# A change to a kernel

A Trainium2 kernel in raw Bass. Each change is traced through the code before it is run; then its result is given, and at the end why.

## The inputs

From the reference program:

~~~python
D_MODEL = 1024
BATCH = 1
SEQ = 512
DEPTH = 1
MEM_LEN = 256
RMS_EPS = 1e-6
RW_HEADS = 8
RW_HEAD_DIM = 64
RW_WIDTH = RW_HEADS * RW_HEAD_DIM
DECAY_LORA = 64
AAA_LORA = 64
LNX_EPS = 64e-5
L2_EPS = 1e-12
SW_HEADS = 8
SW_KV_HEADS = 2
SW_GROUP = SW_HEADS // SW_KV_HEADS
SW_HEAD_DIM = 64
SW_WIDTH = SW_HEADS * SW_HEAD_DIM
SW_KV_WIDTH = SW_KV_HEADS * SW_HEAD_DIM
WINDOW = 128
BLOCK = 128
ROPE_THETA = 10000.0
NEG_INF = -1e30
X_HEADS = 4
X_HEAD_DIM = 128
X_WIDTH = X_HEADS * X_HEAD_DIM
N_BRANCHES = 3
IN_SPLITS = (RW_WIDTH, RW_WIDTH, RW_WIDTH, DECAY_LORA, AAA_LORA, RW_WIDTH,
             SW_WIDTH, SW_KV_WIDTH, SW_KV_WIDTH, SW_WIDTH,
             X_WIDTH, X_WIDTH,
             N_BRANCHES * D_MODEL)
IN_WIDTH = sum(IN_SPLITS)
N_MEM = 256
A_HEADS = 8
HEAD_DIM = 64
A_WIDTH = A_HEADS * HEAD_DIM
IDX_HEADS = 4
IDX_DIM = 64
TOPK_MAX = 256
Q_BLOCK = 128
B_GROUPS = 8
B_WIDTH = D_MODEL - A_WIDTH
CONV_B_WIDTH = 31
MIX_WIDTH = A_WIDTH + B_WIDTH
D_FF = 2816
def setup_inputs(seed=0):
    out = dict(first_inputs(seed))
    for name, value in second_inputs(seed + 1).items():
        if name != "x":
            out[name + "_2"] = value
    return out
def setup_inputs(seed=0):
    import zlib
    import numpy as np
    out = dict(_drawn_inputs(seed))
    spreads = {}
    factors = {'mem_norm_g': 8.0,
     'w2': 3.443,
     'a0': 2.819,
     'k_k': 3.345,
     'lnx_g': 2.698,
     'lnx_b': 8.0,
     'q_norm_g': 8.0,
     'k_norm_g': 8.0,
     'sinks': 8.0,
     'xq_norm_g': 8.0,
     'xk_norm_g': 8.0,
     'norm_mix_g_2': 3.431,
     'conv_b_b_2': 3.574,
     'ln_b_g_2': 5.698,
     'ln_b_b_2': 7.142,
     'norm_cross_g_2': 8.0,
     'norm_mem_g_2': 8.0,
     'norm_ffn_g_2': 3.988,
     'ffn_conv_b_2': 6.032,
     'norm_final_g_2': 2.952}
    for name, (base, spread) in spreads.items():
        noise = np.random.default_rng([zlib.crc32(name.encode()), seed]).standard_normal(out[name].shape)
        drawn = base * np.exp(spread * noise) if base else spread * noise
        out[name] = __import__('jax').numpy.asarray(drawn.astype(out[name].dtype))
    for name, factor in factors.items():
        out[name] = (out[name] * factor).astype(out[name].dtype)
    return out
~~~

## The kernel

This version passes the check below. Parts that the changes do not touch are left out, as marked.

~~~python
import math
from contextlib import ExitStack
import numpy as np
import concourse.bass as bass
from concourse import mybir
P = 128
T = 512
NT = T // P
D = 1024
KD = D // P
M = 256
HD = 64
# ... lines 13 to 17 left out
SEL = NT - 1
RING = 4
PB = 8
MASKED = -1e30
TAKEN = -3.3e38
EXP_HALF = math.exp(-0.5)
LN_SHIFT = 30
# ... lines 25 to 42 left out
def constants():
# ... lines 44 to 48 left out
    row, col = i[:, None], i[None, :]
# ... lines 50 to 73 left out
    after = np.where(col > row, MASKED, 0.0)
# ... lines 75 to 80 left out
        self.sem, self.n = sem, 0
# ... lines 82 to 84 left out
def build(nc, xt, memt, mem2t, weights, cols_d, cst_d, wa2_d, pos_d, pos2_d, out_d):
# ... lines 86 to 90 left out
    ADD, SUB, MUL, MAX, MIN = ALU.add, ALU.subtract, ALU.mult, ALU.max, ALU.min
    with ExitStack() as ctx:
# ... lines 93 to 102 left out
        trig = sb("trig", [P, 2, T])
# ... lines 104 to 119 left out
        ya, yb, yc = take(4, T), take(4, T), take(4, T)
# ... lines 121 to 137 left out
        E = [xq[:, 0], xq[:, 1], xq[:, 2], xq[:, 3], km2[:, 0], km2[:, 1]]
# ... lines 139 to 179 left out
        pos2_raw = take(T)
        ang = take(2, T)
# ... lines 182 to 211 left out
        def col(name, i=0, n=1, of=cols):
            o, m = COLS[name]
            assert i + n <= m
            return of[:, o + i:o + i + n]
        def con(name, i=0, n=P):
            o, m = CST[name]
            return cst[:, o + i * n:o + (i + 1) * n]
# ... lines 219 to 222 left out
        cst_in, cols_in, wa2_in, pos_in, pos2_in, mem_in, mem2_in, out_done = (signal(n) for n in (
            "cst_in", "cols_in", "wa2_in", "pos_in", "pos2_in", "mem_in", "mem2_in", "out_done"))
# ... lines 225 to 230 left out
        halves, trig_ready = signal("halves"), signal("trig_ready")
# ... lines 232 to 234 left out
        lora_ready, decay_ready, exps_ready, head_done, rk_ready = (signal(n) for n in (
            "lora_ready", "decay_ready", "exps_ready", "head_done", "rk_ready"))
        th_ready, silu_done = signal("th_ready"), signal("silu_done")
# ... lines 238 to 244 left out
        merged_ready = signal("merged_ready")
# ... lines 246 to 260 left out
        sin_ready, decay_th, u_zero = (signal(n) for n in ("sin_ready", "decay_th", "u_zero"))
# ... lines 262 to 275 left out
        stage("attention fill", *[A8] * (4 + 4 + 8 + 4))
        QUARTERS = (("dve", 0), ("dve", 0), ("dve", 0), ("dve", 2 * KD))
        stage("gates", *[*QUARTERS, V4, V4] * len(GATES))
        GATE_SETS = len(GATES)
        GATE_PAIRS = 7 + 2 + 2
# ... lines 281 to 284 left out
        stage("w_out", *[("dve", 2 * KD)] * FAST)
# ... lines 286 to 302 left out
        def stage_groups(name, after):
            return groups[start[name]:start[after]]
        FILL1 = stage_groups("attention fill", "gates")
        CROSSKV = [(who, n or KD) for who, n in stage_groups("cross kv", "conv norm")]
        GATED = [("dve", 4), ("dve", 4), ("dve", 4), ("act", 2), ("dve", 4), ("dve", 4)] * GATE_SETS
        nblocks = sum(n for _, n in groups)
        assert nblocks == weights.shape[0] * PB, (nblocks, weights.shape)
        NPANEL = nblocks // PB
# ... lines 311 to 318 stand in the diff
        for q in range(GATE0, GATE0 + 24 * len(GATES), 48):
            for a, n in ((0, 8), (8, 4), (12, 8), (20, 4)):
# ... lines 321 to 336 left out
        for j in range(4):
            edges = [0, 2, 4, 6, 8, 10, 11] if j % 2 == 0 else [0, 1, 3, 5, 7, 9, 11]
            for a, b in zip(edges, edges[1:]):
                CHUNKS.append((j, a, b, len(source)))
# ... lines 341 to 343 left out
        for first in (GLU - 64, OUT2 + 32, OUT2 + 32 + 64):
            at = source.index(first)
            assert source[at:at + 64] == [*range(first, first + 64)]
            source[at:at + 64] = [first + KD * tile + b for tile in PAIRED for b in range(KD)]
        assert sorted(source) == [*range(nblocks)]
        panel_parts, panel_count = [], []
        for p in range(NPANEL):
            ids = source[p * PB:(p + 1) * PB]
            parts = [0] + [b for b in range(1, PB) if ids[b] != ids[b - 1] + 1 or ids[b] % PB == 0] + [PB]
            panel_parts.append([(a, b, ids[a] // PB, ids[a] % PB) for a, b in zip(parts, parts[1:])])
            panel_count.append(len(panel_parts[p]) + (panel_count[p - RING] if p >= RING else 0))
        last_user = []
        nb = 0
        for g, (_, n) in enumerate(groups):
            nb += n
            while len(last_user) < nb // PB:
                last_user.append((dense_done, g + 1))
# ... lines 361 to 373 left out
        FASTS = ("w_out", "cross q", "cross o")
        FIRST_SET = {"front sets": 0, "gates": 6, "gates a": 14, "w_out": 18, "cross q": 22, "cross o": 26}
# ... lines 376 to 393 left out
        def window_jobs():
            jobs = []
            for b in range(NT):
                k0 = max(b - 1, 0) * P
                nk = (b + 1) * P - k0
                for kv in range(2):
                    for u_ in range(2):
                        rows, pairs = slice(64 * u_, 64 * u_ + 64), slice(2 * kv, 2 * kv + 2)
                        score = [[(memq[rows, 2 * kv + i, tok(b)], skd[rows, kv, k0:k0 + nk])] for i in range(2)]
                        pv = [(lambda o, rows=rows: o[rows, 0:2 * P],
                               [(sv[:, k0 // P + s, kv * HD:kv * HD + HD], lambda pt, s=s: pt[:, 2 * s * P:2 * (s + 1) * P])
                                for s in range(nk // P)])]
                        mask = con("causal", 1) if b == 0 else con("band", 0, 2 * P)
                        head = COLS["sinks"][0] + 4 * kv + u_
                        jobs.append((nk, HD ** -0.5, score, mask, cols[:, head:head + 3:2], pv,
                                     lambda o, rows=rows: o[rows, 0:2 * P].rearrange("p (i t) -> p i t", i=2),
                                     yb[rows, pairs, tok(b)], yb[rows, pairs, tok(b)]))
            return jobs
        def memory_jobs():
            jobs = []
            for hd in range(4):
                for j in range(2):
                    score = [[(xq[:, hd, tok(2 * j + u_)], km[:, hd, :])] for u_ in range(2)]
                    pv = [(lambda o: o[:, 0:2 * P],
                           [(vm[:, s, tok(hd)], lambda pt, s=s: pt[:, 2 * s * P:2 * (s + 1) * P]) for s in range(2)])]
                    dst = yc[:, hd, tok(j, 2 * P)]
                    jobs.append((M, P ** -0.5, score, None, None, pv, lambda o: o[:, 0:2 * P], dst, dst))
            return jobs
        def sparse_jobs():
            jobs = []
            for b in range(NT):
                nk = (b + 1) * P
                mask = con("causal", 1) if b == 0 else sel[:, b - 1, 0:nk]
                n = 2 if b < 2 else 1
                for p0 in range(0, 4, n):
                    for u_ in range(2):
# ... lines 430 to 433 left out
                        jobs.append((nk, HD ** -0.5, score, mask, None, pv,
# ... lines 435 to 437 left out
        def cross_jobs():
            jobs = []
            for hd in range(4):
                for j in range(2):
# ... lines 442 to 445 left out
                    jobs.append((M, (2 * P) ** -0.5, score, None, None, pv,
# ... lines 447 to 455 left out
                j for j in (i - 4, i - 3) if paired_with(i - 4, first) and j < n]
        def taken_in(i, n, first):
# ... lines 458 to 465 stand in the diff
        POOL_TAPS = TAPS - 1 + SPLIT - 1
        def even_fills(i):
# ... lines 468 to 474 left out
        def _(pe):
# ... lines 476 to 660 left out
            def stream(list_of_srcs):
                for srcs in list_of_srcs:
                    yield from dense_pairs(srcs)
            def fill(work, pairs=1):
                for _ in range(pairs):
                    next(work, None)
            def finish(work):
                for _ in work:
                    pass
# ... lines 670 to 672 left out
            def dense_tokens_pairs(src, tiles, n=P, normed=False):
                o = dense_bank()
                w = [weight() for _ in range(KD)]
                for t in range(tiles):
                    for c in range(KD):
                        if normed and t == 0:
                            next_h()
                        last = mm(o[:, t * n:(t + 1) * n], src[:, c, tok(t)], w[c][:, 0:n], start=c == 0, stop=c == KD - 1)
                        if t == tiles - 1 and c == KD - 1:
                            end_group(last)
                        if c % 4 == 3:
                            yield
# ... lines 685 to 705 left out
            def norm_sums(ones, norms, tiles, n=T, first=0):
                for i in range(norms):
                    o = take_bank("a")
                    for c in range(tiles):
                        state["sq"] += 1
                        pe.wait_ge(sq_ready.sem, state["sq"])
                        s = slot(first + i * tiles + c)
                        last = mm(o[:, 0:n], ones, s[:, 0:n], start=c == 0, stop=c == tiles - 1)
                    a_done.inc(last)
            def norm_total():
                state["total"] += 1
                pe.wait_ge(total_ready.sem, state["total"])
                single("a", con("ones"), slot(0))
# ... lines 719 to 722 left out
            def attention(jobs, work=iter(()), fills=even_fills, inject={}, first=99):
                n = len(jobs)
                v_of = []
                v_of_jobs.append(v_of)
                def scores(js):
                    lists, lasts = [], []
                    for j in js:
                        nk, _, score, *_ = jobs[j]
                        v_of.append(state["v"])
                        o = take_bank("v")
                        lists.append([(o[:, u_ * nk:(u_ + 1) * nk], a, b, c == 0, c == len(parts) - 1)
# ... lines 734 to 738 left out
                def weighed(js):
                    lists, lasts = [], []
                    for j in js:
# ... lines 742 to 745 left out
                        lists.append([(view(o), vs, ps(pt), s == 0, s == len(parts) - 1)
# ... lines 747 to 751 left out
                for i in range(n + 3):
                    ready = weighed_in(i, n, first)
                    scores(scored_in(i, n, first))
                    fill(work, fills(i)[0])
                    if len(ready) == 2:
                        weighed(ready)
                    if 2 <= i <= n + 1:
# ... lines 759 to 764 left out
                        for s in range(nk // P):
                            for u_ in range(U):
                                last = nc.tensor.transpose(o[:, (U * s + u_) * P:(U * s + u_ + 1) * P],
                                                           pbuf[:, u_ * nk + s * P:u_ * nk + (s + 1) * P], con("ident"))
                        a_done.inc(last)
                    fill(work, fills(i)[1])
                    if len(ready) == 1:
                        weighed(ready)
                    fill(work, fills(i)[2])
                    for f in inject.get(i, ()):
                        f()
            hs = [h[:, c, :] for c in range(KD)]
# ... lines 777 to 790 left out
            single("a", con("ones"), mem_squares[:, 0, :], M)
            memory_keys(1)
            for n in range(4):
                for _ in dense_tokens_pairs(memg, 2, normed=n == 0):
# ... lines 795 to 797 left out
            work = plain_sets("front sets", 6)
            fill(work, 7 + 2)
            norm_sums(con("ones"), 2, 1, M)
            fill(work)
            norm_sums(con("ones"), 2, 1, M, first=2)
            fill(work, 4 + 7 + 2)
            norm_sums(con("ones"), 2, 1)
# ... lines 805 to 818 stand in the diff
            dense(h)
            work = stream([hs] * 20)
            pe.wait_ge(norm_applied.sem, 2 + 4 + 4)
            def decay_sums(i):
                pe.wait_ge(lora_ready.sem, 1)
                single("a", wa2[0:64, tok(i)], lwa[0:64, :])
                single("a", wa2[64:128, tok(i)], lwa[64:128, :])
            def bonus_sum(i):
                pe.wait_ge(rk_ready.sem, i + 1)
# ... lines 828 to 844 stand in the diff
            ybs, ycs = ([y[:, c, :] for c in range(4)] for y in (yb, yc))
            work = gate_stream(ybs, ycs)
# ... lines 847 to 849 left out
            for t in range(NT):
                for hb in range(2):
                    it = 2 * t + hb
                    heads = [(4 * hb + j, (4 * hb + j) // 2, 64 * (j % 2)) for j in range(4)]
                    def gram(o, slot_, lhs, rhs):
                        done = []
                        for j, (hd, i, p0) in enumerate(heads):
                            at = (2 * slot_ + j // 2) * P
                            done.append(mm(o[:, j % 2, at:at + P], lhs[p0:p0 + 64, i, tok(t)], rhs[p0:p0 + 64, i, tok(t)],
                                           start=True, stop=True))
                        return done[2:]
                    def chunk_gram(o, slot_, lhs, rhs):
                        done = []
                        for j, (hd, i, p0) in enumerate(heads):
# ... lines 864 to 868 left out
                            done.append(last)
# ... lines 870 to 884 left out
                    if it == 0:
                        pe.wait_ge(o_read.sem, gates_from)
                    fill(work, 2)
                    if hb == 0:
                        for src in (bb, kk, k, v):
                            o = take_bank("a")
                            for i in range(4):
                                last = nc.tensor.transpose(o[:, tok(i)], src[:, i, tok(t)], con("ident"))
                            a_done.inc(last)
                    for l in range(1, 6):
# ... lines 895 to 900 left out
                        fill(work)
                        if l == 1:
                            pe.wait_ge(gram_ready.sem, 3 * it + 2)
                            pe.wait_ge(tm_ready.sem, 4 * (t + 1))
                            o = take_bank("a")
                            vh = vT[:, 4 * hb * HD:4 * (hb + 1) * HD].rearrange("p (h d) -> p h d", h=4)
                            a_done.inc(chunk_products(o, AK, vh))
                        pe.wait_ge(y_ready.sem, n_ml)
                        pe.wait_ge(xt_ready.sem, n_ml + it)
# ... lines 910 to 913 left out
                        v_done.inc(chunk_products(o, YT, XT))
                        if l == 1:
# ... lines 916 to 926 stand in the diff
                    for j, (hd, i, p0) in enumerate(heads):
                        last = mm(o[p0:p0 + 64, (j // 2) * P:(j // 2 + 1) * P], WU[:, j, 0:HD], RB[:, tok(j)], start=True, stop=True)
# ... lines 929 to 954 left out
                    fill(work, 2)
                pe.wait_ge(mn_ready.sem, 2 * (t + 1))
                if t == NT - 1:
                    finish(work)
                    last_fill = plain_sets("gates a", 4)
                    pe.wait_ge(o_read.sem, state["o"])
                for c in range(2):
# ... lines 962 to 964 left out
                    if cc == 7:
                        fill(last_fill)
# ... lines 967 to 981 left out
            fill(last_fill)
            for i in range(4):
                pe.wait_ge(lnx_ready.sem, 1)
                single("v", con("head_ones"), rwy[:, i, :])
                fill(last_fill)
            fill(last_fill)
            pe.wait_ge(v_read.sem, state["v"])
            fill(last_fill, 2)
            bufs["lo"] = gn_sq
            norm_sums(con("head_ones"), 2, 1)
            fill(last_fill)
            norm_sums(con("head_ones"), 2, 1, first=2)
            bufs["lo"] = sq
            finish(last_fill)
            for j in range(8):
                if j == 0:
                    pe.wait_ge(norm_applied.sem, 2 + 8 + 5 + 4 + 4)
                if j == 2:
                    state["total"] += 1
                    pe.wait_ge(total_ready.sem, state["total"])
                    single("a", con("ones"), mem2_squares[:, 0, :], M)
# ... lines 1003 to 1008 left out
            fast_stage("w_out", merged, lambda: pe.wait_ge(merged_ready.sem, 4), lambda: pe.wait_ge(merged_ready.sem, 8))
            NA = 2 + 8 + 5 + 4 + 4
            dense_scaled(PAIRED)
            dense_tokens(h, NT, 68)
            work = stream([hs] * 12)
            pe.wait_ge(dense_dve.sem, reads("dve", start["index"] + 1))
            for i in range(2):
                single("v", con("rot2"), qi[:, i, :])
            fill(work, 2)
            pe.wait_ge(dense_act.sem, reads("act", start["index"] + 2))
            single("v", con("rot2"), kraw)
            fill(work, 2)
            pe.wait_ge(rope_done.sem, 6 + 3)
            for t in range(SEL):
                nk = (2 + t) * P
                for hd in range(4):
                    p0 = 64 * (hd % 2)
                    single("a", qi[p0:p0 + 64, hd // 2, tok(1 + t)], kid[p0:p0 + 64, 0:nk], nk)
                    fill(work, hd % 2)
            fill(work, 22)
# ... lines 1029 to 1053 left out
            work = cross_kv()
# ... lines 1055 to 1084 left out
            attention(cross_jobs(), inject={1: [lambda: pe.wait_ge(qc_ready.sem, 8)]})
# ... lines 1086 to 1160 left out
        def _(act):
# ... lines 1162 to 1169 left out
            def do(ins, sig=act_chain):
                sig.inc(ins)
                act.wait_ge(sig.sem, sig.n)
# ... lines 1173 to 1181 left out
            def norm_squares(srcs, n=T, scales=None, after=None, first=0, applied=None):
                act.wait_ge(norm_applied.sem, st["norm"] if applied is None else applied)
                for i, s in enumerate(srcs, first):
                    if after is not None:
                        act.wait_ge(dense_dve.sem, after + i + 1)
                    do(fn(slot(i)[:, 0:n], s, ACT.Square, scale=1.0 if scales is None else scales[i]),
                       sq_ready if after is None else square_ready)
            def norm_rinv(cnt, ln_scale, eps, out_bias="zero", n=T, refined=False, first=0, between=None):
                for i in range(first, first + cnt):
                    o = a_in()
                    if refined:
                        do(fn(mean_square(i)[:, 0:n], o[:, 0:n], ACT.Identity, bias=eps, scale=ln_scale))
                    do(fn(slot(i)[:, 0:n], o[:, 0:n], ACT.Ln, bias=eps, scale=ln_scale), a_read)
                if between is not None:
                    between()
                for i in range(first, first + cnt):
                    do(fn(slot(i)[:, 0:n], slot(i)[:, 0:n], ACT.Exp, bias=col(out_bias), scale=-0.5), rinv_ready)
                st["norm"] += cnt
# ... lines 1200 to 1205 left out
            def silu_in(dst):
                o = dense_in()
                n = st["th"]
                if n >= 2:
                    act.wait_ge(silu_done.sem, n - 1)
                do(fn(dst, o[:, :], ACT.Copy, scale=0.5))
                do(fn(thz[:, n % 2], o[:, :], ACT.Tanh, scale=0.5), th_ready)
                dense_act_inc()
                st["th"] += 1
# ... lines 1215 to 1219 left out
            def raw_tile(n):
                o = dense_in()
                if n >= 2:
                    act.wait_ge(raw_used.sem, n)
                do(fn(raw[:, n % 2, 1:T + 1], o[:, :], ACT.Copy), raw_ready)
                dense_act_inc()
# ... lines 1226 to 1230 left out
            def read_through(reading, stage_, pairs):
                while reading["done"] < through(stage_, pairs):
                    if stage_[reading["done"]][0] == "act":
                        reading["todo"].pop(0)()
                    reading["done"] += 1
            def attention(jobs, stage_=(), todo=(), fills=even_fills, before={}, first=99):
                n = len(jobs)
                v_of = v_of_jobs.pop(0)
                reading = {"done": 0, "todo": list(todo)}
                for i in range(n + 2):
                    read_through(reading, stage_, issued(fills, i - 2))
                    if i in before:
                        before[i]()
                    if i < n:
                        nk, scale, score, mask, sinks, *_ = jobs[i]
                        st["p"] += 1
                        act.wait_ge(bias_ready.sem, st["p"])
                        s = (st["p"] - 1) % 4
                        sbuf = bufs["att"][0][:, s]
                        raw_scores = sbuf
                        if mask is None:
                            act.wait_ge(v_done.sem, v_of[i] + 1)
                            raw_scores = bank[2 + v_of[i] % 2]
                        for u_ in range(len(score)):
                            if sinks is not None:
                                do(fn(small[:, s, 6 + u_:7 + u_], sinks[:, u_:u_ + 1], ACT.Exp, bias=small[:, s, 2 + u_:3 + u_], scale=1.0))
                            do(fn(sbuf[:, u_ * nk:(u_ + 1) * nk], raw_scores[:, u_ * nk:(u_ + 1) * nk], ACT.Exp,
                                  bias=small[:, s, 2 + u_:3 + u_], scale=scale, accum_out=small[:, s, 4 + u_:5 + u_]),
                               exp_done if u_ == len(score) - 1 else act_chain)
                    if i >= 2:
                        nk, _, score, *_ = jobs[i - 2]
                        o = a_in()
                        st["pt"] += 1
                        if st["pt"] > 2:
                            act.wait_ge(o_done.sem, st["pt"] - 2 + (i >= 4 and paired_with(i - 4, first)))
                        w = len(score) * nk
                        do(fn(bufs["att"][1][:, (st["pt"] - 1) % 2, 0:w], o[:, 0:w], ACT.Copy), pt_ready)
                        a_read_inc()
                        read_through(reading, stage_, issued(fills, i - 1) + fills(i)[0])
                read_through(reading, stage_, 4 * len(stage_))
# ... lines 1271 to 1295 left out
            norm_rinv(1, 1.0 / D, col("eps6"))
# ... lines 1297 to 1299 left out
            norm_rinv(4, 1.0 / P, col("eps6"), n=M, refined=True)
            act.wait_ge(trig_ready.sem, 1)
            do(fn(trig[:, :, :], trig[:, :, :], ACT.Sin), sin_ready)
# ... lines 1303 to 1307 left out
            norm_rinv(4, 1.0 / P, col("eps6"), refined=True)
            def silu_of(n):
                if n >= 2:
                    act.wait_ge(silu_done.sem, n - 1)
# ... lines 1312 to 1319 left out
            norm_rinv(2, 1.0 / HD, col("eps6"), refined=True)
# ... lines 1321 to 1324 left out
            norm_rinv(2, 1.0 / HD, col("eps6"), refined=True, first=2)
            norm_rinv(1, 1.0 / HD, col("eps6"), refined=True, first=4)
            nc.scalar.preload_act_table_set("exp_and_others")
            copy_dense(sv, dense_in()[:, :].rearrange("p (s d) -> p s d", s=NT))
            act.wait_ge(raw_used.sem, 1)
            raw_tile(0)
            def kk_squares():
                act.wait_ge(raw_used.sem, 1 + 1)
# ... lines 1333 to 1341 stand in the diff
                o = a_in()
                do(fn(E[0], o[:, :], ACT.Tanh, bias=col("w0", i, of=half), scale=0.5), decay_th)
                a_read_inc()
                o = a_in()
                do(fn(E[5], o[:, :], ACT.Tanh, bias=col("a0", i, of=half), scale=0.5), decay_th)
                a_read_inc()
            def decay_exps(i):
                act.wait_ge(decay_ready.sem, i + 1)
                do(fn(E[1], E[2], ACT.Exp))
# ... lines 1351 to 1362 stand in the diff
            reading = {"done": 0, "todo": [gate] * GATE_SETS}
            act.wait_ge(o_read.sem, 24)
            for t in range(NT):
                for hb in range(2):
                    it = 2 * t + hb
                    read_through(reading, GATED, GATE_PAIRS * it)
                    if hb == 0:
# ... lines 1370 to 1376 left out
                    for l in range(1, 6):
# ... lines 1378 to 1380 left out
                        if l == 1:
                            o = a_in()
                            do(fn(aT[:, 4 * hb:4 * hb + 4, HD:P], o[:, 0:4 * HD].rearrange("p (h d) -> p h d", h=4), ACT.Copy), av_ready)
                            a_read_inc()
                        read_through(reading, GATED, GATE_PAIRS * it + 1 + l)
                    o = a_in()
                    if it:
                        act.wait_ge(mn_ready.sem, it)
                    do(fn(WU, o[:, :].rearrange("p (h d) -> p h d", h=4), ACT.Copy), wu_ready)
                    a_read_inc()
                    read_through(reading, GATED, GATE_PAIRS * it + 7)
            read_through(reading, GATED, GATE_PAIRS * GATE_SETS)
# ... lines 1393 to 1407 left out
                    do(fn(slot(i), x[:, tile, :], ACT.Square), square_ready)
            bufs.update(att=(SP2, PT2), sq=sq_hi2)
# ... lines 1410 to 1421 stand in the diff
                if i >= 2:
                    act.wait_ge(u_ready.sem, i - 1)
# ... lines 1424 to 1480 left out
            attention(sparse_jobs(), CROSSKV,
# ... lines 1482 to 1489 left out
            norm_squares([x[:, i, :] for i in range(KD)], after=reads("dve", start["w_out_2"] - 1))
# ... lines 1491 to 1494 left out
            attention(cross_jobs())
# ... lines 1496 to 1498 left out
            norm_rinv(1, 1.0 / D, col("eps6"))
# ... lines 1500 to 1528 left out
        def _(dve):
# ... lines 1530 to 1537 left out
            def do(ins, sig=dve_chain):
                sig.inc(ins)
                dve.wait_ge(sig.sem, sig.n)
# ... lines 1541 to 1543 left out
            def tt(out, a, b, op, sig=dve_chain):
                do(V.tensor_tensor(out, a, b, op), sig)
# ... lines 1546 to 1562 left out
            def read_through(reading, stage_, pairs):
                while reading["done"] < through(stage_, pairs):
                    f = reading["todo"].pop(0)
                    if f is not None:
                        f()
                    reading["done"] += 1
# ... lines 1569 to 1586 left out
            def angles(src, name, sig, which, raw_=tmp[:, 0], out=trig):
                dve.wait_ge(src.sem, 16)
                copy(tmp[:, 1], raw_.bitcast(i32))
                if which:
                    dve.wait_ge(rope_done.sem, 6)
                ts1(tmp[:, 1], tmp[:, 1], col(name), MUL)
                for c in range(2):
                    ts(tmp[:, 2], tmp[:, 1], 1 / (2 * math.pi), 0.25 * c, MUL, ADD)
                    ts(tmp[:, 2], tmp[:, 2], ROUND, ROUND, ADD, SUB)
                    a = tmp[:, 1]
                    for part in TWO_PI:
                        stt(tmp[:, 3], tmp[:, 2], -part, a, MUL, ADD)
                        a = tmp[:, 3]
                    if c:
                        ts1(tmp[:, 3], tmp[:, 3], col("half_pi"), ADD)
                    ts(out[:, c], tmp[:, 3], math.pi - 4e-7, -math.pi + 4e-7, MIN, MAX, sig if c else dve_chain)
# ... lines 1603 to 1648 left out
            def attention(jobs, stage_=(), todo=(), fills=even_fills, after={}, first=99):
                n = len(jobs)
                reading = {"done": 0, "todo": list(todo)}
# ... lines 1652 to 1730 left out
            def operand_sums(t1, t2, t3, t4, b11, b12, b21, b22, sig):
                tt(t1, b12, b11, SUB)
                tt(t2, b22, t1, SUB)
                tt(t4, b21, t2, SUB)
                tt(t3, b22, b12, SUB, sig)
            def weight_sums(out, a11, a12, a21, a22):
                tt(out[0], a21, a22, ADD, wsum_ready)
                tt(out[1], out[0], a11, SUB, wsum_ready)
                tt(out[2], a11, a21, SUB, wsum_ready)
                tt(out[3], a12, out[1], SUB, wsum_ready)
# ... lines 1741 to 1743 left out
            def fast_weights(name, n, parts=range(4)):
                g = start[name] + n * (6 if name == "gates" else 1)
                if n >= 2 and name != "gates":
                    dve.wait_ge(dense_done.sem, g - 1)
                a, b = (panel(group_panel(g) + i) for i in range(2))
                a11, a12, a21, a22 = a[:, 0:4], a[:, 4:8], b[:, 0:4], b[:, 4:8]
                out = [o.rearrange("p (a b) -> p a b", a=4) for o in set_sums(name, n)]
                for i in parts:
                    l, r_, op = ((a21, a22, ADD), (out[0], a11, SUB), (a11, a21, SUB), (a12, out[1], SUB))[i]
                    tt(out[i], l, r_, op, wsum_ready)
# ... lines 1754 to 1775 left out
            fast_weights("front sets", 0)
            early, late_ = ([h[:, c0:c0 + 4, t0:t0 + HT] for c0 in (0, 4)] for t0 in (0, HT))
            tt(t_h[0], late_[0], early[0], SUB, t_ready)
            tt(t_h[2], late_[1], late_[0], SUB, t_ready)
            tt(t_h[1], late_[1], t_h[0], SUB, t_ready)
            tt(t_h[3], early[1], t_h[1], SUB, t_ready)
            fast_weights("front sets", 1)
            plain_take("front sets", 0, xq[:, 0:2, :])
            angles(pos_in, "freq", trig_ready, 0)
            fast_weights("front sets", 2)
# ... lines 1786 to 1789 left out
            fast_weights("front sets", 3)
            for n in range(2):
                plain_take("front sets", 2 + n, yc[:, 2 * n:2 * n + 2, :])
                fast_weights("front sets", 4 + n)
# ... lines 1794 to 1802 left out
            dve.wait_ge(sin_ready.sem, 1)
            mixed = []
            def shifted(n):
                dve.wait_ge(raw_ready.sem, n + 1)
                cur, prev = raw[:, n % 2, 1:T + 1], raw[:, n % 2, 0:T]
                dst, m = MIXED[n]
# ... lines 1809 to 1821 stand in the diff
                dve.wait_ge(cst_in.sem, 16)
                do(V.tensor_tensor_scan(E[1], con("restart", 0, T), E[0], 0.0, MUL, ADD))
                sums = E[1].rearrange("p (c t) -> p c t", t=C)
# ... lines 1825 to 1832 stand in the diff
                stt(E[0], r[:, i, :], col("r_k", i), k[:, i, :], MUL, MUL, rk_ready)
                tt(bb[:, i, :], kk[:, i, :], E[5], MUL)
            def decay_apply(i):
                assert 8 + i in mixed
                dve.wait_ge(exps_ready.sem, i + 1)
                stt(kk[:, i, :], kk[:, i, :], -1.0, E[3], MUL, MUL)
                tt(bb[:, i, :], bb[:, i, :], E[4], MUL)
                tt(k[:, i, :], k[:, i, :], E[4], MUL)
                tt(r[:, i, :], r[:, i, :], E[1], MUL)
# ... lines 1842 to 1862 stand in the diff
                a, b = halves_of(dense_in())
                copy(c21, a)
                tt(c11, c21, b, ADD, dense_dve)
# ... lines 1866 to 1878 left out
            def gated(n, i):
                if i and n + 1 < GATE_SETS:
                    fast_weights("gates", n + 1)
# ... lines 1882 to 1887 left out
            reading = {"done": 0, "todo": [f for n in range(GATE_SETS) for f in (
                first_quarter, second_quarter, third_quarter, last_quarter,
                lambda n=n: gated(n, 0), lambda n=n: gated(n, 1))]}
            dve.wait_ge(silu_done.sem, 12)
            fast_weights("gates", 0)
# ... lines 1893 to 1907 left out
            incl = mask4(con("inclT"))
            def chunk4(name, i=0):
                return con(name, i, C).unsqueeze(1).unsqueeze(1).broadcast_to([P, 2, 2, C])
# ... lines 1911 to 1915 left out
            for t in range(NT):
                for hb in range(2):
                    it = 2 * t + hb
                    read_through(reading, GATED, GATE_PAIRS * it)
                    o = v_pair()
                    if it:
                        dve.wait_ge(ml_ready.sem, 5 * it)
                    tt(g4(AB), chunk_product(o, 0), chunk4("strictC"), MUL, gram_ready)
                    if it:
                        dve.wait_ge(wu_ready.sem, it)
# ... lines 1926 to 1934 left out
                    for l in range(1, 6):
# ... lines 1936 to 1947 left out
                        read_through(reading, GATED, GATE_PAIRS * it + 2 + l)
                    rs = r[:, 2 * hb:2 * hb + 2, tok(t)]
# ... lines 1950 to 1952 left out
                    copy(rwy[:, 2 * hb:2 * hb + 2, tok(t)], o[:, 0:2 * P].rearrange("p (i t) -> p i t", i=2), v_read)
                    o = v_in()
                    eye64 = con("ident64", 0, HD).unsqueeze(1).broadcast_to([P, 4, HD])
                    tt(tmp[:, 1, 0:4 * HD].rearrange("p (q d) -> p q d", q=4), o[:, 0:4 * HD].rearrange("p (q d) -> p q d", q=4), eye64, ADD, v_read)
                    mt = MT[:, :, 2 * hb * HD:2 * (hb + 1) * HD]
                    copy(mt, tmp[:, 1, 0:4 * HD].rearrange("p (c d) -> p c d", c=2))
# ... lines 1959 to 1965 stand in the diff
                    if cc:
                        o = v_in()
# ... lines 1968 to 1971 left out
                            tt(tmp[:, 2, 0:4 * HD], o[:, 0:4 * HD], NN[:, c], ADD, v_read)
                            src = tmp[:, 2, 0:4 * HD]
# ... lines 1974 to 1979 stand in the diff
            for i in range(4):
                o = v_in()
                stt(rwy[:, i, :], o[:, :], -1.0 / HD, rwy[:, i, :], MUL, ADD, v_read)
                signal_now(lnx_ready)
            fast_weights("gates a", 1)
            plain_take("gates a", 0, gates_a[:, 0:2, :])
            bufs["lo"] = gn_sq
            for i in range(4):
                if i == 2:
                    fast_weights("gates a", 2)
                ri = rinv_in(i)
                stt(tmp[:, 0], rwy[:, i, :], col("lnx_g", i), ri, MUL, MUL)
                stt(tmp[:, 0], tmp[:, 0], col("lnx_b", i), bonus[:, i, :], ADD, ADD)
                tt(ya[:, i, :], tmp[:, 0], ya[:, i, :], MUL, norm_applied)
# ... lines 1994 to 2000 stand in the diff
            plain_take("gates a", 3, gates_a[:, 6:8, :])
            def fast_operand(src, k, n=1):
# ... lines 2003 to 2007 left out
                if k < 4:
                    tt(t1, part(k, 1), part(k, 0), SUB, operand_ready if last else dve_chain)
                else:
                    tt(t2, part(k, 1), t1, SUB)
                    tt(t3, part(k, 1), part(k - 4, 1), SUB)
                    tt(t4, part(k, 0), t2, SUB, operand_ready if last else dve_chain)
# ... lines 2014 to 2031 left out
            def fast_add(name, scale, gain, between={}):
                for n in range(FAST):
# ... lines 2034 to 2040 left out
                    if n + 2 < FAST:
                        fast_weights(name, n + 2)
# ... lines 2043 to 2046 left out
            for j in range(8):
                dve.wait_ge(gates_th.sem, j // 2 + 1)
                o = dense_in()
# ... lines 2050 to 2057 stand in the diff
                if j < split:
                    o = bank[2 + j]
                stt(x[:, j, :], o[:, :], s, x[:, j, :], MUL, ADD, dense_dve)
# ... lines 2061 to 2074 left out
                        norm_applied if i == KD - 1 else dve_chain)
            for i in range(4):
                dve.wait_ge(x_in[i].sem, 2 * 16)
# ... lines 2078 to 2083 stand in the diff
                rope(qi[:, i, :], qi[:, i, :])
            dve.wait_ge(dense_act.sem, reads("act", start["index"] + 2))
            rope_keys()
            dve.wait_ge(dense_act.sem, reads("act", start["index"] + 3))
            for t in range(NT):
                ts1(vwi[:, t, HD:HD + 4], vwi[:, t, HD:HD + 4], 0.5, MUL)
            for t in range(SEL):
# ... lines 2091 to 2099 left out
                tt(sc[:, t, nk - P:nk], sc[:, t, nk - P:nk], con("causal", 1), ADD)
# ... lines 2101 to 2139 left out
            after = {t: (lambda t=t: selected(t)) for t in range(SEL)}
            after.update({i: (lambda i=i: conv_taps(4 if i < 16 else 3)) for i in range(SEL, 25)})
            attention(sparse_jobs(), CROSSKV, [None] * 16, sparse_fills, after, first=0)
            assert st["tap"] >= len(rest)
# ... lines 2144 to 2146 left out
            for j in range(KD):
# ... lines 2148 to 2150 left out
                if j == 5:
                    fast_weights("cross q", 0)
# ... lines 2153 to 2155 left out
            fast_weights("cross q", 1)
            ri = rinv_in(0)
            for n in range(FAST):
# ... lines 2159 to 2161 left out
                if n + 2 < FAST:
                    fast_weights("cross q", n + 2)
            signal_now(norm_applied)
            after = {i: (lambda i=i: fast_weights("cross o", i // 4, [i % 4])) for i in range(8)}
            after[5] = lambda: (fast_weights("cross o", 1, [1]), fast_operand(oc, 0, 2))
            after[7] = lambda: (fast_weights("cross o", 1, [3]), fast_operand(oc, 2, 2))
            after[9] = lambda: fast_operand(oc, 4, 2)
            after[11] = lambda: fast_operand(oc, 6, 2)
            attention(cross_jobs(), after=after)
# ... lines 2171 to 2300 left out
        def _(pool):
            G = nc.gpsimd
            def do(ins, sig=pool_chain):
                sig.inc(ins)
                pool.wait_ge(sig.sem, sig.n)
# ... lines 2306 to 2314 left out
            for t in range(NT):
                for hb in range(2):
                    pool.wait_ge(gram_ready.sem, 3 * (2 * t + hb) + 1)
# ... lines 2318 to 2325 left out
            pool.dma_start(pos2_raw.bitcast(i32), pos2_d).then_inc(pos2_in.sem, 16)
# ... lines 2327 to 2363 left out
def kernel(**inputs):
# ... lines 2365 to 2367 left out
    def tiles(m):
# ... lines 2369 to 2396 left out
    stream = np.concatenate([p.reshape(-1, P, P) for p in parts])
# ... lines 2398 to 2439 left out
~~~

## The check

Each version is built for the chip and then run in the instruction-level simulator with its race detector on. The run must end, and the outputs must be finite and agree with the reference within bounds. A version can fail by a data race, a semaphore race, a deadlock, NaN or inf, wrong values, a read of memory that it has not written, or a refusal by the build. The simulator fills memory that was never written with NaN and refuses most reads of bytes that still belong to an earlier tile. The race detector takes semaphore waits and drains, with what follows from them, as order. Queue order serves between TensorE's matmuls and transposes, except in the row-tile case below; on another engine it does not order a compute instruction's write after an earlier compute instruction's read, whatever the distance. It also counts as data races, when nothing orders them, two engines on one PSUM bank and 32-partition quadrant, reads included; two matmuls from different row tiles of one tiling mode into one bank and quadrant; and two Pool instructions in which different Q7 cores both read or both write the same 16 partitions, the cores being counted from each operand's start partition. A wait on an engine's compute instruction covers its earlier compute instructions. Most reads of SBUF or PSUM bytes last written under another tensor's name are refused, padding included.

## Change 1, to the kernel above

~~~diff
--- before.py
+++ after.py
@@ -311,8 +311,8 @@
         GLU, FRONT, OUT2_CONV, OUT2 = 696, 760, 952, 984
         QKV, XQ, YB, YC, YA, LWA, K_, R_, V_ = (KD * g for g in (8, 14, 18, 22, 26, 30, 31, 35, 39))
         source = [*range(QKV), *range(XQ, YB), *range(YC, YA), *range(QKV, XQ), *range(LWA, K_),
-                  *range(YB, YC), *range(K_, R_)]
-        for i in range(4):
+                  *range(K_, R_), *range(R_, R_ + KD), *range(YB, YC), *range(V_, V_ + KD)]
+        for i in range(1, 4):
             source += [*range(R_ + KD * i, R_ + KD * (i + 1)), *range(V_ + KD * i, V_ + KD * (i + 1))]
         source += range(YA, LWA)
         GATE0 = V_ + 4 * KD
@@ -458,8 +458,11 @@
             return [j for j in (i - 4,) if 0 <= j < first and j < n] + [
                 j for j in (i - 5, i - 4) if paired_with(i - 5, first) and j < n]
         v_of_jobs = []
-        KK_AT = 13
-        DECAY_AT = (13, 17, 19, 22)
+        KK_AT = 8
+        KK_TILES = {9: (0, 1, 2), 10: (3,)}
+        TANH_AT = (11, 17, 20, 23)
+        KEYS_AT = (13, 18, 21, 24)
+        APPLY_AT = (15, 19, 22, 25)
         MIXED = [(lwa, 12)] + [(k[:, i, :], 4 + i) for i in range(4)] + [
             (dst[:, i, :], m + i) for i in range(4) for dst, m in ((r, 0), (v, 8))]
         SPLIT = 14
@@ -805,14 +808,15 @@
             fill(work)
             norm_sums(con("ones"), 2, 1, first=2)
             fill(work, 4 + 7 + 4)
+            finish(work)
+            work = stream([hs])
+            fill(work, 2)
             pe.wait_ge(cst_in.sem, 16)
             norm_sums(con("head_ones"), 2, 1)
             finish(work)
-            work = stream([hs])
-            fill(work, 3)
+            work = dense_tokens_pairs(h, NT)
+            fill(work, 2)
             norm_sums(con("head_ones"), 2, 1, first=2)
-            finish(work)
-            work = dense_tokens_pairs(h, NT)
             fill(work, 4)
             norm_sums(con("head_ones"), 1, 1, first=4)
             finish(work)
@@ -828,17 +832,12 @@
                 single("v", con("head_ones"), E[0])
             inject = {i: [] for i in range(99)}
             for i in range(4):
-                inject[DECAY_AT[i] + 2].append(lambda i=i: bonus_sum(i))
-                if i:
-                    inject[DECAY_AT[i]].append(lambda i=i: decay_sums(i))
+                inject[APPLY_AT[i]].append(lambda i=i: bonus_sum(i))
+                inject[TANH_AT[i] - 1].append(lambda i=i: decay_sums(i))
             def rotated():
                 pe.wait_ge(rope_done.sem, 6)
-            def first_decay():
-                norm_sums(con("head_ones"), 4, 1)
-                decay_sums(0)
             inject[7].append(rotated)
-            assert KK_AT == DECAY_AT[0]
-            inject[KK_AT].append(first_decay)
+            inject[KK_AT].append(lambda: norm_sums(con("head_ones"), 4, 1))
             pe.wait_ge(wa2_in.sem, 16)
             attention(memory_jobs() + window_jobs(), work, inject=inject, first=8)
             finish(work)
@@ -916,11 +915,12 @@
                             o = take_pair("o")
                             for last in gram(o, 0, k, r):
                                 o_done.inc(last)
+                    fill(work)
                     pe.wait_ge(xt_ready.sem, n_ml + it + 1)
                     pe.wait_ge(av_ready.sem, it + 1)
                     o = take_bank("a")
                     a_done.inc(chunk_products(o, XT, aT[:, 4 * hb:4 * hb + 4, :], P))
-                    fill(work, 2)
+                    fill(work)
                     pe.wait_ge(wu_ready.sem, it + 1)
                     pe.wait_ge(gram_ready.sem, 3 * it + 3)
                     o = take_bank("v")
@@ -1333,9 +1333,10 @@
                 do(fn(lwa[0:64, :], lwa[0:64, :], ACT.Tanh), lora_ready)
                 act.wait_ge(raw_used.sem, 1 + 5)
                 norm_squares([k[:, i, :] for i in range(4)], scales=[col("k_k", i) for i in range(4)])
+            def kk_rinv():
+                norm_rinv(4, 2.0 ** LN_SHIFT, col("kk_eps"), "kk_bias")
             def decay_tanh(i):
                 if i == 0:
-                    norm_rinv(4, 2.0 ** LN_SHIFT, col("kk_eps"), "kk_bias")
                     act.wait_ge(halves.sem, 1)
                 else:
                     act.wait_ge(head_done.sem, i)
@@ -1351,12 +1352,13 @@
                 do(fn(E[4], E[2], ACT.Exp, scale=-1.0))
                 do(fn(E[3], E[3], ACT.Exp))
                 do(fn(gexp[:, i, 0:7], gexp[:, i, 0:7], ACT.Exp), exps_ready)
-            before = {KK_AT: kk_squares}
+            before = {KK_AT: kk_squares, KK_AT + 1: kk_rinv}
             for i in range(4):
-                before[DECAY_AT[i] + 1] = lambda i=i: decay_tanh(i)
-                before[DECAY_AT[i] + 2] = lambda i=i: decay_exps(i)
+                before[TANH_AT[i]] = lambda i=i: decay_tanh(i)
+                before[TANH_AT[i] + 1] = lambda i=i: decay_exps(i)
             attention(memory_jobs() + window_jobs(), FILL1,
-                      [lambda n=n: silu_in(yb[:, n]) for n in range(4)] + [lambda n=n: raw_tile(n) for n in range(1, 13)] +
+                      [lambda n=n: raw_tile(n) for n in range(1, 6)] + [lambda n=n: silu_in(yb[:, n]) for n in range(4)] +
+                      [lambda n=n: raw_tile(n) for n in range(6, 13)] +
                       [lambda n=n: silu_in(ya[:, n]) for n in range(4)], before=before, first=8)
             act.wait_ge(head_done.sem, 4)
             act.wait_ge(silu_done.sem, 12)
@@ -1410,12 +1412,11 @@
             o = a_in()
             do(fn(mem2_squares[:, 0, :], o[:, 0:M], ACT.Ln, bias=col("eps6"), scale=1.0 / D), a_read)
             do(fn(mem2_squares[:, 0, :], mem2_squares[:, 0, :], ACT.Exp, bias=col("zero"), scale=-0.5), rinv_ready)
-            act.wait_ge(merged_ready.sem, 8)
-            act.wait_ge(trig_ready.sem, 2)
-            do(fn(trig[:, :, :], ang[:, :, :], ACT.Sin), sin_ready)
             added_squares(0)
             st["norm"] += 1
             norm_rinv(1, 1.0 / D, col("eps6"))
+            act.wait_ge(trig_ready.sem, 2)
+            do(fn(trig[:, :, :], ang[:, :, :], ACT.Sin), sin_ready)
             copy_dense(kraw, dense_in()[:, :])
             copy_dense(vwi, dense_in()[:, 0:NT * 68].rearrange("p (t d) -> p t d", t=NT))
             def glu_gate(i):
@@ -1809,13 +1810,12 @@
                 tt(tmp[:, 2], prev, cur, SUB)
                 stt(dst, tmp[:, 2], col("mu", m), cur, MUL, ADD, raw_used)
                 mixed.append(m)
-            def kk_apply():
-                for i in range(4):
+            def kk_apply(tiles):
+                for i in tiles:
                     ri = rinv_in(i)
                     ts1(tmp[:, 0], ri, 1e12, MIN)
                     stt(kk[:, i, :], k[:, i, :], col("k_k", i), tmp[:, 0], MUL, MUL, norm_applied)
             def decay_sums(i):
-                assert {4 + i, i} <= set(mixed)
                 dve.wait_ge(decay_th.sem, 2 * i + 1)
                 half_decay = -0.5 * EXP_HALF
                 ts(E[0], E[0], half_decay, half_decay, MUL, ADD)
@@ -1825,8 +1825,10 @@
                 tt(gexp[:, i, 0:7], sums[:, 0:7, C - 1], sums[:, 0:7, C // 2 - 1], SUB)
                 tt(gexp[:, i, 0:7], gexp[:, i, 0:7], sums[:, 1:8, C // 2 - 1], ADD)
                 tt(E[2].rearrange("p (c t) -> p c t", t=C), sums, sums[:, :, C // 2 - 1:C // 2].broadcast_to([P, T // C, C]), SUB)
+                tt(E[3], E[2], E[0], SUB, decay_ready)
+            def decay_keys(i):
+                assert {4 + i, i} <= set(mixed)
                 dve.wait_ge(decay_th.sem, 2 * i + 2)
-                tt(E[3], E[2], E[0], SUB, decay_ready)
                 ts(E[5], E[5], 0.5, 0.5, MUL, ADD)
                 ts(tmp[:, 0], E[5], -1.0, col("k_a", i), ADD, MUL)
                 stt(k[:, i, :], tmp[:, 0], 1.0, k[:, i, :], ADD, MUL)
@@ -1842,21 +1844,21 @@
                 o = v_in()
                 tt(bonus[:, i, :], o[:, :], v[:, i, :], MUL, v_read)
                 signal_now(head_done)
-            def first_decay():
-                kk_apply()
-                decay_sums(0)
             after = {}
             for i in range(4):
                 after[1 + i] = lambda i=i: rope_query(i)
-                after[DECAY_AT[i] + 1] = lambda i=i: decay_sums(i)
-                after[DECAY_AT[i] + 2] = lambda i=i: decay_apply(i)
+                after[TANH_AT[i]] = lambda i=i: decay_sums(i)
+                after[KEYS_AT[i]] = lambda i=i: decay_keys(i)
+                after[APPLY_AT[i]] = lambda i=i: decay_apply(i)
             for s in range(2):
                 after[5 + s] = lambda s=s: rope_key(s)
-            after[KK_AT + 1] = first_decay
-            after[10] = lambda: dve.wait_ge(silu_done.sem, 8)
+            for i, tiles in KK_TILES.items():
+                after[i] = lambda tiles=tiles: kk_apply(tiles)
+            after[12] = lambda: dve.wait_ge(silu_done.sem, 8)
             shifted(0)
             dve.wait_ge(silu_done.sem, 4)
-            attention(memory_jobs() + window_jobs(), FILL1, [None] * 4 + [lambda n=n: shifted(n) for n in range(1, 13)] + [None] * 4,
+            attention(memory_jobs() + window_jobs(), FILL1, [lambda n=n: shifted(n) for n in range(1, 6)] + [None] * 4 +
+                      [lambda n=n: shifted(n) for n in range(6, 13)] + [None] * 4,
                       after=after, first=8)
             c11, c12, c21, c22 = (gate_out.rearrange("p a b -> p (a b)")[:, HT * i:HT * (i + 1)] for i in range(4))
             def first_quarter():
@@ -1959,7 +1961,8 @@
                     o = v_in()
                     copy(NN[:, :, 2 * hb * HD:2 * (hb + 1) * HD], o[:, 0:4 * HD].rearrange("p (c d) -> p c d", c=2), v_read)
                     signal_now(mn_ready)
-                    read_through(reading, GATED, GATE_PAIRS * it + 9)
+                    if hb == 0:
+                        read_through(reading, GATED, GATE_PAIRS * it + 9)
                 for c in range(2):
                     cc = 2 * t + c
                     src = NN[:, c]
@@ -1974,6 +1977,7 @@
                     if cc < 7:
                         tt(St[:, (cc + 1) % 2].rearrange("p (i d) -> p i d", i=4), src.rearrange("p (i d) -> p i d", i=4),
                            gexp[:, :, cc:cc + 1].broadcast_to([P, 4, HD]), MUL, state_ready)
+                read_through(reading, GATED, GATE_PAIRS * (2 * t + 1) + 9)
             read_through(reading, GATED, GATE_PAIRS * GATE_SETS)
             signal_now(lnx_ready)
             fast_weights("gates a", 0)
@@ -1994,7 +1998,6 @@
             bufs["lo"] = sq
             plain_take("gates a", 1, gates_a[:, 2:4, :])
             fast_weights("gates a", 3)
-            angles(pos2_in, "freq2", trig_ready, 1, pos2_raw, ang)
             plain_take("gates a", 2, gates_a[:, 4:6, :])
             for i in range(KD):
                 add_square(i, of=mem2_squares)
@@ -2050,8 +2053,7 @@
                 stt(tmp[:, 0], gates_a[:, j, :], 1.0, o[:, :], ADD, MUL, dense_dve)
                 tt(merged[:, j, :], tmp[:, 0], partial[j], ADD, merged_ready)
                 fast_operand(merged, j)
-                if j == 5:
-                    fast_weights("w_out", 0)
+            fast_weights("w_out", 0)
             fast_weights("w_out", 1)
             def add_tile(j, s=1.0, split=0):
                 o = dense_in()
@@ -2078,6 +2080,7 @@
             fast_add("w_out", 0.5, "norm_mix_g", {0: mem2_norm})
             for s in range(4):
                 do(V.memset(u[:, s, 0:TAPS - 1], 0.0), u_zero if s == 3 else dve_chain)
+            angles(pos2_in, "freq2", trig_ready, 1, pos2_raw, ang)
             scaled_start(qi[:, 0], qi[:, 1])
             dve.wait_ge(sin_ready.sem, 2)
             for i in range(2):
~~~

### Trace

1. Hunks in order.
 - `source`: order of the "attention fill" weights becomes K×4, R0, YB×4, V0, R1, V1, R2, V2, R3, V3, YA.
 - Schedule tables: `KK_AT` 13→8; `KK_TILES`, `TANH_AT`, `KEYS_AT`, `APPLY_AT` replace `DECAY_AT`.
 - PE front: `norm_sums` of the window norms moves relative to `finish(work)`, the key stream and the token stream ("a" and dense banks).
 - PE `inject`: bonus at `APPLY_AT`, `decay_sums` at `TANH_AT - 1`, kk sums at 8.
 - PE recurrence: one of two fills moves ahead of the `xt_ready` wait.
 - ACT: `kk_rinv` split out; `before` table; todo order raw 1–5, yb, raw 6–12, ya.
 - ACT: second `Sin` moves after `norm_rinv`; the `merged_ready` wait goes.
 - DVE: `kk_apply(tiles)`, `decay_keys` split off; `after` table; todo order; `silu_done` wait at 12.
 - DVE recurrence: `+ 9` read deferred for `hb == 1`.
 - DVE: second `angles` moves after `fast_add("w_out", ...)`; `fast_weights("w_out", 0)` moves after the j loop.

2. Weight order. Does each group meet its own columns? `MIXED` is lwa, k0..k3, r0, v0, r1, v1, ... Raw 1..4 are K_, raw 5 is R_0, four silu tiles are YB, raw 6 is V_0, raw 7 R_1. ACT and DVE todo lists hold 5, 4, 7, 4 entries, 20 in all, the count of A8 groups. The source adds the same blocks once each, so `assert sorted(source) == [*range(nblocks)]` holds. Every moved range is a multiple of 8 blocks, so panels keep whole groups.

3. kk chain. `kk_squares` waits `raw_used` 1+5, thus shifted 0..4, that is four groups, 16 pairs of 80, before step 8. It previously needed eight groups, 32 pairs, by 13. `even_fills` is left out; at about three pairs a step, steps 0..6 give 21. PE's sums are in `inject[8]`, ACT's `kk_rinv` in `before[9]`, DVE's `kk_apply` in `after[9]` and `after[10]`. The offsets 0, 0, 1, 1 repeat the old 13, 13, 14, 14, except that `kk_apply` of tile 3 now comes at offset 2. The "a" order on PE is transposes of job 6, then four sums; ACT takes job 6 at the end of step 8, then four in `before[9]`. The orders agree.

4. First decay. `inject[10]` issues two "a" groups; ACT reads them in `before[11]` after the transposes read at step 10. ACT writes E[0] = `xq[:, 0]`. Might PE still read xq? The memory jobs are 0..7; the `a_done` wait for a matmul of step 10 covers them. DVE `decay_sums(0)` at 11 waits `decay_th` 1, so its E[1], E[2] writes follow too. It ends with `tt(E[3], E[2], E[0], SUB, decay_ready)`; ACT's exps at 12 overwrite E[1] (`sums`) only after that. `decay_keys` at 13 waits `decay_th` 2, touches E[5], tmp, k, E[0], bb, none of which the exps use. E[0] is read into E[3] before being overwritten. Both orders close.

5. Later heads. ACT's tanh for 1, 2, 3 at 17, 20, 23 waits `head_done` 1, 2, 3, signalled by `decay_apply` at 15, 19, 22. PE's bonus at 15, 19, 22, 25 waits `rk_ready` from keys at 13, 18, 21, 24. `inject[19]` holds bonus(1) then decay_sums(2); the "v" and "a" banks differ. PE runs to `n + 3`, i ≤ 26. Does DVE run `after[25]` for n = 24? The cross attention, with 8 jobs, has `after[11]`, so DVE reaches at least n+3 = 27. ACT's last `before` is 24, inside `n + 2`.

6. Assertions. Keys(1) at 18 needs r1, group 11; previously group 11 also, at 18. Keys(2), (3) at 21, 24 need groups 13 and 15, formerly checked at 20 and 23. Apply needs v0..v3, groups 10, 12, 14, 16, at 15, 19, 22, 25, never earlier than before.

7. Bonus parity. Are "v" reads still in the order of "v" writes? The old even/odd positions were 15, 19, 21, 24; 22 is new and 24 jobs end at 23. `scores(scored_in(...))` takes a list, so jobs 22 and 23 may be scored together at step 22 ahead of the bonus. Whether DVE then handles both at 22 before `after[22]` is in left-out lines. This remains a risk, not a finding.

8. yb gate. `after[12]` waits `silu_done` 8, nine groups or 36 pairs. First window output is job 8; `taken_in` gives j in (i-5, i-4), so step 13. The wait precedes it. ACT's step 13 starts with `read_through` before its `bias_ready` wait, and that covers steps 0..11, about 36 pairs; a tight count but its exact fills are not printed.

9. PE front. Does finishing earlier starve an engine? The second sums formerly came with three key pairs issued; now the key group is done and two token pairs are begun. ACT's waits `norm_rinv` 2, 2, 1 keep their order. The bank count of the dense ring is left out.

10. Recurrence fill. PE pairs per iteration: 2 + 5 + 2 + 2 = 11 = `GATE_PAIRS`. Group edges are 2, 4, 6, 7, 9, 11. Pair 8, now before the XT products, opens the fifth group. With a two-bank ring it needs the third group, which DVE reads at l = 4 (11·it + 6). The group at pair 7 is not needed yet. No cycle.

11. Deferred `+ 9` read. For t < 3 PE's next fill is after its c loop, and DVE reads the group after the same loop. At t = 3 PE runs `if cc == 7: fill(last_fill)` inside the loop. A dense bank still holding the fifth group of set 7 would now be read only after DVE's cc = 7. Would PE block before producing what DVE awaits? PE first executes `pe.wait_ge(o_read.sem, state["o"])`, which suits use of the "o" banks by `last_fill`; the bank choice is left out. An open deadlock risk.

12. Sin and angles. `trig_ready` 2 now comes from DVE after `fast_add`; DVE's earlier reads of trig are covered by it. PE work is covered by the `a_done` behind `norm_rinv`. ACT's norm precedes its `trig_ready` wait and DVE needs only `rope_done` 6 and pos2, so no cycle. `pos2_raw` and `ang` come from `take`; whether later tiles share those bytes is not printed. DVE waits `sin_ready` 2 before rope.

13. `fast_weights("w_out", 0)` later: PE needs its sums only in `fast_stage("w_out", ...)`, after the gates groups. Its two panels are just held longer. Closed.

14. Weighing. No printed line breaks. The riskiest new access is ACT's early write of E[0] over xq, closed by the `a_done` wait. Remaining doubts are the cc = 7 bank (deadlock) and the bonus order at 22. A pass is the likelier forecast; a deadlock is the next.

Verdict before the run: it passes the check (chance of passing: 66 in 100).

### Result

The version deadlocked.

~~~text
DeadlockException: Deadlock detected!
simulate(): machine quiescent with 22 timeline(s) still parked — deadlock:
  Core 0: DVE waits for PE, PE waits for DVE.
  Core 0: DVE is stuck at I-10794 (TensorTensor, kernel.py:1546): vbank_done (Sem119) is 160 and must be >= 161. PE I-3630 (Matmult, kernel.py:972) would add 1, but comes 12 instructions after I-3617, where PE is stuck; 43 more instructions would add to it.
  Core 0: PE is stuck at I-3617 (Matmult, kernel.py:566): dense_read_by_dve (Sem118) is 54 and must be >= 55. DVE I-10798 (TensorScalarPtr, kernel.py:1552) would add 1, but comes 2 instructions after I-10794, where DVE is stuck; 62 more instructions would add to it.
  Core 0: PL is stuck at I-14139 (DMACopy, kernel.py:2329): lnx_ready (Sem160) is 0 and must be >= 1. DVE I-10808 (EventSemaphore, just before kernel.py:1546) would add 1, but comes 7 instructions after I-10794, where DVE is stuck; 4 more instructions would add to it.
  Core 0: ACT is stuck at I-7581 (EventSemaphore, just before kernel.py:1187): lnx_rea
~~~

## Trying a fix

Step 11: PE I-3617, the `cc == 7` fill, needs `dense_read_by_dve` 55; DVE I-10794 needs `vbank_done` 161 first, and its deferred `+ 9` read, likely I-10798, follows. The read must precede the c loop at `t == NT - 1` only; other rounds keep the deferral.

~~~diff
--- before.py
+++ after.py
@@ -1962,5 +1962,5 @@
                     copy(NN[:, :, 2 * hb * HD:2 * (hb + 1) * HD], o[:, 0:4 * HD].rearrange("p (c d) -> p c d", c=2), v_read)
                     signal_now(mn_ready)
-                    if hb == 0:
+                    if hb == 0 or t == NT - 1:
                         read_through(reading, GATED, GATE_PAIRS * it + 9)
                 for c in range(2):
~~~

In the last round DVE again frees the fifth group's bank before it waits for the state products, as in the passing version, and PE has issued those pairs by then. The later `read_through` to the same count does nothing. The hidden risk lies after this point: the moved second `angles`, whose `pos2_raw` and `ang` bytes may be shared, and the dropped `merged_ready` wait. No such overlap is printed, so a pass is likelier. Chance of passing: 77 in 100.

The patched version passed the check.

The run confirms that the circle is gone and that no second fault stops the version in the simulator; the patched version was not run on a chip. The patch cures the fault and gives up the deferral only for `hb == 1` of the last trip. By the printed order a read just before the `cc == 7` `v_in()` would also break the circle and keep the deferral through `cc` 6, so "must precede the c loop" in the try was too strict; that placement was not run. That `I-10798` is the deferred read, and which group it frees, rests on left-out lines.

## Why change 1 failed

What decides is a rule of waits: two engines hang when each waits for an increment that the other issues only after its own blocked instruction. It comes from the message and the printed order of the waits. Before the change the `+ 9` read stood ahead of the c loop in every trip, so the bank was free before PE's fill inside that loop. For t < 3 no fill is printed inside it. A chip would hang as well: the Trainium skill's page on debugging hangs names unsatisfiable semaphore waits as a cause.

The trace in hindsight. Step 11 stood at the right place and quoted `if cc == 7: fill(last_fill)`, but left it as "An open deadlock risk". It set `pe.wait_ge(o_read.sem, state["o"])` against it as suiting "o" banks, although it had itself said that a dense bank holding the fifth group of set 7 would be read only after DVE's cc = 7. Step 14 then said "No printed line breaks", named ACT's early write of E[0] as the riskiest new access and put a pass ahead of the deadlock.

Step 10 had already worked with a two-bank ring. Carried into the last trip, where PE has issued the fifth and sixth groups of set 7 by the end of `finish(work)`, that count would have made the deadlock the likelier forecast. The banks that `last_fill` uses are in left-out lines, so only the message settles that its fill waits for a read by DVE.

The doubt of step 7, the bonus order at step 22, was not a fault here. The patched version keeps those lines and passes.

To carry over. When a consumer's read of a shared bank is moved past a loop, check every trip whose waits or fills differ, here the last: a producer fill inside that loop may need the very bank while the consumer waits in the loop for a later instruction of the producer.
